# A change to a kernel

A Trainium2 kernel in raw Bass. Each change is traced through the code before it is run; then its result is given, and at the end why.

## The inputs

From the reference program:

~~~python
D_MODEL = 1024
BATCH = 1
SEQ = 256
DEPTH = 2
D_MIX = D_MODEL
DN_HEADS = 4
DN_HEAD_DIM = 128
DN_WIDTH = DN_HEADS * DN_HEAD_DIM
DN_CONV = 4
CHUNK = 64
SC_WIDTH = D_MIX - DN_WIDTH
SC_GROUPS = 4
SC_GROUP_DIM = SC_WIDTH // SC_GROUPS
SC_CONV = 3
D_FF = ((8 * D_MODEL + 3 * 256 - 1) // (3 * 256)) * 256
W_IN_COLS = 4 * DN_WIDTH + 2 * DN_HEADS + 3 * SC_WIDTH
EPS = 1e-6
GRID_W = 64
CTX_LEN = 256
HEAD_DIM = 128
N_HEADS = D_MODEL // HEAD_DIM
N_KV_HEADS = N_HEADS // 4
Q_GROUP = N_HEADS // N_KV_HEADS
Q_BLOCK = 128
ATTN_SCALE = HEAD_DIM ** -0.5
ROPE_THETA = 10000.0
ROPE_PAIRS = HEAD_DIM // 4
CONV_WIDTH = 31
CONV_CH = D_MODEL
POOL_WINDOWS = (2, 4, 8, 16)
POOL_GROUPS = len(POOL_WINDOWS)
POOL_CH = D_MODEL
POOL_GROUP_CH = POOL_CH // POOL_GROUPS
N_BRANCH = 3
D_FF_2 = 2816
FFN_CONV_WIDTH = 3
N_MOD = 6
ATTN_W = N_HEADS * HEAD_DIM
KV_W = N_KV_HEADS * HEAD_DIM
Q_END = ATTN_W
K_END = Q_END + KV_W
V_END = K_END + KV_W
CONV_END = V_END + 2 * CONV_CH
def setup_inputs(seed=0):
    out = dict(first_inputs(seed))
    for name, value in second_inputs(seed + 1).items():
        if name != "x":
            out[name + "_2"] = value
    return out
def setup_inputs(seed=0):
    import zlib
    import numpy as np
    out = dict(_drawn_inputs(seed))
    spreads = {}
    factors = {'dn_norm_g': 5.152,
     'sc_norm_g': 3.256,
     'norm2_g': 3.066,
     'final_norm_g': 2.856,
     'ctx_2': 8.0,
     'c_ctx_2': 4.547,
     'b_ada_2': 5.207,
     'b_in_2': 8.0,
     'q_gain_2': 8.0,
     'k_gain_2': 8.0,
     'conv_dw_b_2': 8.0,
     'conv_ln_g_2': 61.652,
     'conv_ln_b_2': 64.0,
     'conv_pw_b_2': 45.429,
     'pool_scale_2': 7.33,
     'b_out_2': 32.426,
     'ffn_dw_b_2': 23.899}
    for name, (base, spread) in spreads.items():
        noise = np.random.default_rng([zlib.crc32(name.encode()), seed]).standard_normal(out[name].shape)
        drawn = base * np.exp(spread * noise) if base else spread * noise
        out[name] = jnp.asarray(drawn.astype(out[name].dtype))
    for name, factor in factors.items():
        out[name] = (out[name] * factor).astype(out[name].dtype)
    return out
~~~

## The kernel

This version passes the check below. Parts that the changes do not touch are left out, as marked.

~~~python
from contextlib import ExitStack
import concourse.bass as bass
from concourse import mybir
import numpy as np
F32 = mybir.dt.float32
ALU = mybir.AluOpType
ACT = mybir.ActivationFunctionType
AX = mybir.AxisListType
P = 128
D = 1024
KD = D // P
SEQ = 256
CTX = 256
TOK = SEQ + CTX
DEPTH = 2
EPS = 1e-6
LN_EPS = 1e-5
HEADS = 4
CONV = 4
SC_CONV = 3
D_FF = 2816
KF = D_FF // P
W_IN_COLS = 3592
B_AT, SC_AT = 2048, 2056
NE = 2 * HEADS
N_HEADS, KV_HEADS = 8, 2
CW = 31
CPAD = CW // 2
POOLS = (2, 4, 8, 16)
PPAD = max(POOLS) // 2
D_IN = 7680
Q_AT, CONV_AT, GATE_AT, POOL_AT, MIX_AT = 0, 1536, 2560, 3584, 4608
ATTN_SCALE = P ** -0.5
ALPHA = (2 * DEPTH) ** 0.25
GRID_W = 64
ROPE_THETA = 10000.0
N_MOD = 6
PC = 256
SLOTS = 6
BANKS = 4
N_ADA = N_MOD * D // PC
ADA_BANKS = 3
KPARTS = ((0, 8), (8, 8), (16, 6))
P1_BA, P1_QKV, P1_Z, P1_GC, P1_HV, P1_GB, P1_ADA, P1_OUT, P1_FFN, P1_DOWN, P1_ALL = (
    0, 2, 8, 10, 12, 14, 16, 40, 44, 66, 78)
C1_QKV, C1_Z, C1_GC, C1_HV, C1_GB, C1_OUT, C1_FFN, C1_DOWN, C1_ALL = 0, 12, 16, 20, 24, 28, 36, 80, 88
P2_CONV, P2_QKV, P2_POOL, P2_G0, P2_PMIX, P2_G2, P2_PW, P2_G1, P2_OUT, P2_FFN, P2_DOWN, P2_ALL = (
    0, 8, 14, 18, 22, 26, 30, 34, 38, 42, 64, 76)
C2_CONV, C2_QKV, C2_POOL, C2_G0, C2_PMIX, C2_G2, C2_PW, C2_G1, C2_OUT, C2_FFN, C2_DOWN, C2_ALL = (
    0, 16, 28, 36, 44, 52, 60, 68, 76, 84, 128, 136)
P2_AT, C2_AT = DEPTH * P1_ALL, DEPTH * C1_ALL
assert P1_ALL % SLOTS == 0 and C1_ALL % BANKS == 0 and C2_ALL % BANKS == 0
N1_IN, N1_L2, N1_MIX, N1_FFN, N1_ALL = 0, 1, 2, 3, 4
N_FINAL = DEPTH * N1_ALL
V1 = {}
for _name, _n in (("norm1", 8), ("dnw", 48), ("scw", 12), ("dng", 1), ("scg", 4), ("norm2", 8),
                  ("alog", 4), ("dtb", 4), ("ada", 48)):
    V1[_name] = sum(n for _, n in V1.values()), _n
V1_N = sum(n for _, n in V1.values())
V2 = {}
for _name, _n in (("bin", 60), ("qg", 1), ("kg", 1), ("cw", CW * KD), ("cb", 8), ("clg", 8),
                  ("clb", 8), ("pwb", 8), ("psc", 8), ("bout", 8), ("l1g", 8), ("l1b", 8), ("l2g", 8),
                  ("l2b", 8), ("fw", 3 * KF), ("fb", KF)):
    V2[_name] = sum(n for _, n in V2.values()), _n
V2_N = sum(n for _, n in V2.values())
LEVELS = 7
TAB = {}
for _name, _n in (("ident", P), ("upper", P), ("cap", P), ("level", LEVELS * P), ("perm", P), ("cos", SEQ),
                  ("sin", SEQ), ("cnt", len(POOLS) * SEQ), ("one", 1), ("inv_d", 1), ("inv_p", 1), ("eps", 1),
                  ("ln_eps", 1)):
    TAB[_name] = sum(n for _, n in TAB.values()), _n
TAB_N = sum(n for _, n in TAB.values())
def tables():
    m, c = np.meshgrid(np.arange(P), np.arange(P), indexing="ij")
    t = np.arange(SEQ)
    out = {"ident": (m == c), "upper": (m <= c), "cap": np.where(m <= c, 0.0, -3e38)}
    out["level"] = np.concatenate(
        [(m // (2 << s) == c // (2 << s)) & (m % (2 << s) < (1 << s)) & (c % (2 << s) >= (1 << s))
         for s in range(LEVELS)], axis=1)
    half = (c // 32) % 2
    out["perm"] = np.where((half == 0) & (m == c + 32), -1.0, 0.0) + np.where((half == 1) & (m == c - 32), 1.0, 0.0)
    pairs = P // 4
    inv = np.float32(ROPE_THETA) ** (-np.arange(pairs, dtype=np.float32) / np.float32(pairs))
    row, col = (t // GRID_W).astype(np.float32), (t % GRID_W).astype(np.float32)
    ang = np.stack([np.outer(inv, row), np.outer(inv, col)]).astype(np.float32)
    ang = np.repeat(ang[:, None], 2, axis=1).reshape(P, SEQ)
    out["cos"], out["sin"] = np.cos(ang), np.sin(ang)
    cnt = np.stack([np.clip(t - w // 2 + w, 0, SEQ) - np.clip(t - w // 2, 0, SEQ) for w in POOLS])
    out["cnt"] = np.broadcast_to((1.0 / cnt).reshape(1, -1), (P, len(POOLS) * SEQ))
    for name, v in (("one", 1.0), ("inv_d", 1.0 / D), ("inv_p", 1.0 / P), ("eps", EPS), ("ln_eps", LN_EPS)):
        out[name] = np.full((P, 1), v)
    return np.concatenate([out[n].astype(np.float32) for n in TAB], axis=1)
class Order:
    def __init__(self, eng, sem):
        self.eng, self.sem, self.base, self.n, self.outer = eng, sem, 0, 0, []
    def __call__(self, ins):
        self.n += 1
        ins.then_inc(self.sem, 1)
    def wait(self):
        self.eng.wait_ge(self.sem, self.base + self.n)
    def enter(self, i, steps, first=0):
        self.outer.append((self.base, self.n, steps))
        self.base = i * steps + (self.base - first * steps)
    def leave(self, turns):
        base, n, steps = self.outer.pop()
        assert self.n - n == steps, ("steps of a turn", self.n - n, steps)
        self.base, self.n = base, n + steps * turns
def flat(v):
    return v.rearrange("p a b -> p (a b)")
def build(nc, x, ctx_in, cond, vec1, vec_final, vec2, tabs, w_in, w_out, w_gate, w_up, w_down,
          w_ada, w_in2, w_pool, w_pw, w_out2, w_up2, w_down2, out):
    with ExitStack() as ctx:
        def sb(name, cols):
            return ctx.enter_context(nc.sbuf_tensor(name, [P, cols], F32))
        def sem(name):
            return ctx.enter_context(nc.semaphore(name))
        W = sb("W", SLOTS * KD * PC)[:, :].rearrange("p (s k n) -> p s k n", s=SLOTS, k=KD)
        X = sb("X", KD * TOK)[:, :].rearrange("p (k t) -> p k t", k=KD)
        Hn = sb("Hn", KD * TOK)[:, :].rearrange("p (k t) -> p k t", k=KD)
# ... lines 120 to 127 left out
        ARENA = 28100
        arena = sb("arena", ARENA)
        ps = ctx.enter_context(nc.psum_tensor("ps", [P, 8, 512], F32))
        at = [0]
        def take(*dims):
            n = int(np.prod(dims))
            v = arena[:, at[0]:at[0] + n]
            at[0] += n
            assert at[0] <= ARENA, at[0]
            if len(dims) == 2:
                v = v.rearrange("p (a b) -> p a b", b=dims[1])
            if len(dims) == 3:
                v = v.rearrange("p (a b c) -> p a b c", b=dims[1], c=dims[2])
            return v
        def T(name, i=0, n=None):
            a, m = TAB[name]
            return tab[:, a + i:a + i + (n or m)]
        def v1(name, i=0, n=1):
            return p1[:, V1[name][0] + i:V1[name][0] + i + n]
        def v2(L, name, i=0, n=1):
            return p2[:, bass.ds(L * V2_N + V2[name][0] + i, n)]
        ident = T("ident")
        def ada_rows(jj):
            return xpad[0:2, jj % 12, CONV - 1:]
# ... lines 152 to 155 left out
        DT = take(NE, P)
        AT = take(NE, P)
# ... lines 158 to 168 left out
        M = take(NE, P)
        MT = take(NE, P)
        Y = take(NE, P)
# ... lines 172 to 192 left out
        GATES = 3
# ... lines 194 to 207 left out
        vec1_loaded, ctx_loaded = sem("vec1_loaded"), sem("ctx_loaded")
        panel_loaded = [sem(f"panel_loaded{s}") for s in range(SLOTS)]
        panels_done = sem("panels_done")
        drained = [sem(f"drained{b}") for b in range(BANKS)]
        act_order, dve_order, pool_order = sem("act_order"), sem("dve_order"), sem("pool_order")
        squares_ready, sums_ready, root_ready, scale_ready, spread_ready = (
# ... lines 214 to 227 left out
        def done(l, j):
            return l * P1_ALL + (SLOTS + j + 1)
        def out_of(l, c):
            return l * (C1_ALL // BANKS) + (c // BANKS + 2)
        def done2(L, j):
            return P2_AT + L * P2_ALL + SLOTS + j + 1
        def out_of2(L, c):
            return (C2_AT + L * C2_ALL + c) // BANKS + 2
        def rows(w, k0=0, n=KD):
            return w.rearrange("(k p) n -> p k n", p=P)[:, k0:k0 + n, :]
# ... lines 238 to 244 left out
        def width(L):
            return TOK if L == 0 else SEQ
        def streams(v, L):
            return v.rearrange("p (s t) -> p s t", t=SEQ)
        def mod(L, m, k, s):
            a = ((L * N_MOD + m) * KD + k) * 2 + s
            return mods[:, a:a + 1]
        def qk_tiles(L):
            return [(c, t) for c in range(10) for t in range(width(L) // P if c < N_HEADS else TOK // P)]
        def items(L):
            return [(h, t, 0 if t < 2 else SEQ, TOK if t < 2 else CTX) for h in range(N_HEADS) for t in range(width(L) // P)]
        def items_before(L):
            return sum(len(items(n)) for n in range(L))
        O_BANKS = (3, 7)
# ... lines 259 to 267 left out
                def put(j, src):
                    load(at_ + j, at_ + j, src)
                def four(j, first):
                    for n in range(4):
                        put(j + n, wi[:, :, first + n * PC:first + (n + 1) * PC])
# ... lines 273 to 300 left out
        def pool_second(pool):
# ... lines 302 to 304 left out
            for L in range(DEPTH):
                S = width(L) // SEQ
                pool.wait_ge(drained[3], out_of2(L, -1))
                for buf, pad in ((cbuf, CPAD), (pbuf, PPAD)):
                    for a in (0, pad + SEQ):
# ... lines 310 to 312 left out
                for c in range(KD):
                    g = c // 2
                    pool.wait_ge(drained[c % BANKS], out_of2(L, C2_POOL + c))
                    w, size = pbuf[:, c, 0:S, :], 1
                    for n in range(g + 1):
# ... lines 318 to 327 left out
        def act_second(act, order, squares, root):
            def chunk(L, j, c, n):
                act.wait_ge(panels_done, done2(L, j))
                return ps[:, c % BANKS, 0:n]
            for L in range(DEPTH):
                n_tok = width(L)
                S = n_tok // SEQ
                for j in range(4):
                    for c in range(2):
                        src = chunk(L, P2_CONV + 2 * j + 1, 2 + c, n_tok)
                        if j:
                            act.wait_ge(drained[c], out_of2(L, C2_CONV + 4 * (j - 1) + c))
                        act.activation(sg[:, c, 0:n_tok], src, ACT.Sigmoid, bias=v2(L, "bin", 20 + 2 * j + c)).then_inc(drained[2 + c], 1)
                for c in range(12):
                    n = n_tok if c < N_HEADS else TOK
                    dst = qk[:, c, 0:n] if c < 10 else vT[:, c - 10, 0:n]
                    act.activation(dst, chunk(L, P2_QKV + c // 2, c, n), ACT.Identity, bias=v2(L, "bin", c)).then_inc(drained[c % BANKS], 1)
                act.wait_ge(drained[1], out_of2(L, C2_QKV + 9))
                squares(pooled[:, :, 0:n_tok], qk[:, 0:N_HEADS, 0:n_tok])
                squares(ksq, qk[:, N_HEADS:10, :])
                act.wait_ge(pads_ready, 4 * L + 4)
                for c in range(KD):
                    src = streams(chunk(L, P2_POOL + c // 2, c, n_tok), L)
                    act.activation(pbuf[:, c, 0:S, PPAD:PPAD + SEQ], src, ACT.Identity, bias=v2(L, "bin", 28 + c)).then_inc(drained[c % BANKS], 1)
                act.wait_ge(v_turned, L + 1)
                act.activation(flat(vt2), flat(ps[:, 4:6, :]), ACT.Copy).then_inc(v_ready, 1)
                root([SUM2 + S_ALL * L + S_QK], len(qk_tiles(L)))
                todo, a0 = items(L), items_before(L)
                def exp(i):
                    act.wait_ge(max_ready, a0 + i + 1)
                    if i >= 2:
                        act.wait_ge(turn_mm, a0 + i - 1)
                    n = todo[i][3]
                    act.activation(prob[:, i % 2, 0:n], ps[:, 4 + i % 2, 0:n], ACT.Exp, bias=stat[:, 1, i % 4:i % 4 + 1], scale=ATTN_SCALE,
                                   accum_out=stat[:, 2, i % 4:i % 4 + 1]).then_inc(exp_ready, 1)
                def output(i):
                    h, t, _, _ = todo[i]
                    act.wait_ge(o_mm, a0 + i + 1)
                    act.activation(qk[:, h, t * P:(t + 1) * P], ps[:, O_BANKS[i % 2], 0:P], ACT.Copy).then_inc(attn_ready, 1)
# ... lines 367 to 378 left out
                def gates(j, c0, first, nth):
                    for c in range(KD):
                        src = chunk(L, j + c // 2, c0 + c, n_tok)
                        g = 24 * L + KD * nth + c
                        if g >= GATES:
                            act.wait_ge(gated, g - GATES + 1)
                        act.activation(sg[:, g % GATES, 0:n_tok], src, ACT.Sigmoid, bias=v2(L, "bin", first + c)).then_inc(drained[c % BANKS], 1)
                gates(P2_G0, C2_G0, 36, 0)
                for c in range(KD):
                    src = streams(chunk(L, P2_PMIX + c // 2, c, n_tok), L)
                    act.activation(pbuf[:, c, 0:S, PPAD:PPAD + SEQ], src, ACT.Copy, scale=v2(L, "psc", c)).then_inc(drained[c % BANKS], 1)
                gates(P2_G2, C2_G2, 52, 1)
                def variance(nth, s_at, src):
                    act.wait_ge(centred, 3 * L + nth + 1)
                    for k in range(2):
                        squares(pooled[:, 4 * k:4 * k + 4, 0:n_tok], src[:, 4 * k:4 * k + 4, 0:n_tok])
                    root([SUM2 + S_ALL * L + s_at + 1], n_tok // P, "ln_eps")
# ... lines 396 to 399 left out
                for c in range(KD):
                    src = streams(chunk(L, P2_PW + c // 2, c, n_tok), L)
                    act.activation(cbuf[:, c, 0:S, CPAD:CPAD + SEQ], src, ACT.Identity, bias=v2(L, "pwb", c)).then_inc(drained[c % BANKS], 1)
                gates(P2_G1, C2_G1, 44, 2)
                variance(1, S_LN1, X)
# ... lines 405 to 413 left out
        def dve_second(dve, order, invert):
            def chunk(L, j, c, n):
                dve.wait_ge(panels_done, done2(L, j))
                return ps[:, c % BANKS, 0:n]
            dve.sem_inc(aconv_ready, 2)
            for L in range(DEPTH):
                n_tok = width(L)
                S = n_tok // SEQ
# ... lines 422 to 434 left out
                def modulate(n_streams, m):
                    for k in range(KD):
                        for s in range(n_streams):
                            ins = dve.tensor_scalar(Hn[:, k, lo_(s):hi_(s)], X[:, k, lo_(s):hi_(s)], mod(L, m + 1, k, s), mod(L, m, k, s),
                                                    ALU.mult, ALU.add)
                    ins.then_inc(h2_ready, 1)
# ... lines 441 to 445 left out
                for j in range(4):
                    for c in range(2):
                        dve.wait_ge(drained[2 + c], out_of2(L, C2_CONV + 4 * j + 2 + c))
                        k = 2 * j + c
                        dve.scalar_tensor_tensor(out=cbuf[:, k, 0:S, CPAD:CPAD + SEQ], in0=streams(ps[:, c, 0:n_tok], L), scalar=v2(L, "bin", 12 + k),
                                                 in1=streams(sg[:, c, 0:n_tok], L), op0=ALU.add, op1=ALU.mult).then_inc(drained[c], 1)
                dve.wait_ge(drained[1], out_of2(L, C2_CONV + 13))
                dve.wait_ge(pads_ready, 4 * L + 4)
                def depthwise(first, end):
# ... lines 455 to 483 left out
                def maximum(i):
                    s, n = i % 4, todo[i][3]
                    dve.wait_ge(score_mm, a0 + i + 1)
                    order(dve.tensor_reduce(stat[:, 0, s:s + 1], ps[:, 4 + i % 2, 0:n], AX.X, ALU.max))
                    order.wait()
                    dve.tensor_scalar(stat[:, 1, s:s + 1], stat[:, 0, s:s + 1], -ATTN_SCALE, None, ALU.mult).then_inc(max_ready, 1)
# ... lines 490 to 499 left out
                for c in range(KD):
                    g = 24 * L + c
                    dve.wait_ge(drained[c % BANKS], out_of2(L, C2_G0 + c))
                    dve.tensor_tensor(qk[:, c, 0:n_tok], qk[:, c, 0:n_tok], sg[:, g % GATES, 0:n_tok], ALU.mult).then_inc(gated, 1)
                def add_branch(nth, c0, branch):
                    for c in range(KD):
                        g = 24 * L + KD * nth + c
                        dve.wait_ge(drained[c % BANKS], out_of2(L, c0 + c))
                        v = streams(sg[:, g % GATES, 0:n_tok], L)
                        order(dve.tensor_tensor(v, v, branch(c), ALU.mult))
                        order.wait()
                        if g >= KD:
                            dve.wait_ge(gated, g - KD + 1)
                        dve.tensor_tensor(qk[:, c, 0:n_tok], qk[:, c, 0:n_tok], sg[:, g % GATES, 0:n_tok], ALU.add).then_inc(gated, 1)
                depthwise(3, 4)
                dve.drain().then_inc(dw_ready, 1)
                add_branch(1, C2_G2, lambda c: pbuf[:, c, 0:S, PPAD:PPAD + SEQ])
                def centre(nth, s_at, sp_at, src):
                    dve.wait_ge(sums_ready, SUM2 + S_ALL * L + s_at + 1)
                    dve.tensor_copy(scales[:, 0:tiles], ps[:, 7, 0:tiles]).then_inc(scale_ready, 1)
                    dve.wait_ge(spread_ready, SP2 + SP_ALL * L + sp_at + 1)
                    for k in range(KD):
                        ins = dve.tensor_tensor(src[:, k, 0:n_tok], src[:, k, 0:n_tok], ps[:, 4, 0:n_tok], ALU.subtract)
                    ins.then_inc(centred, 1)
                    dve.wait_ge(centred, 3 * L + nth + 1)
                    invert([SUM2 + R_ALL * L + R_CONV + nth], tiles)
                    dve.wait_ge(spread_ready, SP2 + SP_ALL * L + sp_at + 2)
                def layer_norm(nth, s_at, sp_at, gain, bias):
                    centre(nth, s_at, sp_at, X)
                    for k in range(KD):
                        order(dve.tensor_tensor(X[:, k, 0:n_tok], X[:, k, 0:n_tok], ps[:, 5, 0:n_tok], ALU.mult))
                    order.wait()
                    for k in range(KD):
                        order(dve.tensor_scalar(X[:, k, 0:n_tok], X[:, k, 0:n_tok], v2(L, gain, k), v2(L, bias, k), ALU.mult, ALU.add))
                    order.wait()
                def add_gated(j, step, c0, m):
                    for c in range(KD):
                        v = chunk(L, j + c // 2 * step, c0 + c, n_tok)
                        for s in range(S):
                            ins = dve.scalar_tensor_tensor(out=X[:, c, lo_(s):hi_(s)], in0=v[:, lo_(s):hi_(s)], scalar=mod(L, m, c, s),
                                                           in1=X[:, c, lo_(s):hi_(s)], op0=ALU.mult, op1=ALU.add)
                        ins.then_inc(drained[c % BANKS], 1)
                    dve.wait_ge(drained[3], out_of2(L, c0 + 7))
                centre(0, S_CONV, 10, co)
                for k in range(KD):
                    ins = dve.tensor_tensor(co[:, k, 0:n_tok], co[:, k, 0:n_tok], ps[:, 5, 0:n_tok], ALU.mult)
                ins.then_inc(lnorm_ready, 1)
                add_branch(2, C2_G1, lambda c: cbuf[:, c, 0:S, CPAD:CPAD + SEQ])
                add_gated(P2_OUT, 1, C2_OUT, 2)
                layer_norm(1, S_LN1, 12, "l1g", "l1b")
                modulate(S, 3)
                order(dve.memset(abuf[:, :, :, 0:1], 0.0))
                order(dve.memset(abuf[:, :, :, 1 + SEQ:2 + SEQ], 0.0))
                dve.wait_ge(h2_ready, 2 * L + 2)
                order(dve.tensor_scalar(X[:, :, 0:n_tok], X[:, :, 0:n_tok], ALPHA, None, ALU.mult))
                order.wait()
                with dve.Fori(0, KF // 2) as i:
                    order.enter(i, 4)
                    for j in range(3):
                        for c in range(2):
                            src, acc = abuf[:, c, 0:S, j:j + SEQ], streams(sg[:, c, 0:n_tok], L)
                            w = v2(L, "fw", 2 * i + (j * KF + c))
                            if j == 0:
                                dve.wait_ge(drained[c], i + out_of2(L, C2_FFN + c))
                                dve.wait_ge(drained[2 + c], i + out_of2(L, C2_FFN - BANKS + 2 + c))
                                order(dve.tensor_scalar(acc, src, w, v2(L, "fb", 2 * i + c), ALU.mult, ALU.add))
                            else:
                                ins = dve.scalar_tensor_tensor(out=acc, in0=src, scalar=w, in1=acc, op0=ALU.mult, op1=ALU.add)
                                if j == 1:
                                    order(ins)
                                else:
                                    ins.then_inc(aconv_ready, 1)
                        if j < 2:
                            order.wait()
                    for c in range(2):
                        dve.wait_ge(asilu_ready, 2 * i + (2 * (KF // 2) * L + c + 1))
                        dve.wait_ge(panels_done, 2 * i + done2(L, P2_FFN + 1))
                        dve.tensor_tensor(flat(hid2[:, bass.ds(2 * i + c, 1), 0:n_tok]), sg[:, c, 0:n_tok], ps[:, 2 + c, 0:n_tok],
                                          ALU.mult).then_inc(drained[2 + c], 1)
                    order.leave(KF // 2)
                add_gated(P2_DOWN + 2, 3, C2_DOWN, 5)
                layer_norm(2, S_LN2, 14, "l2g", "l2b")
                dve.drain().then_inc(x2_ready, 1)
        def pe_second(pe, sums, spread, panel):
            for L in range(DEPTH):
                n_tok = width(L)
                tiles = n_tok // P
                a_p = P2_AT + L * P2_ALL
                def panel2(j, c, rhs, n=n_tok, turn=0, turn_c=0, **more):
                    panel(a_p + j, turn * 16 + 16 * ((a_p + j) // SLOTS + 1), [turn_c + out_of2(L, c + m - BANKS) for m in range(2)], c,
                          lambda k: rhs[:, k, 0:n], n, **more)
                def four(j, c, rhs):
                    for m in range(4):
                        panel2(j + m, c + 2 * m, rhs)
                def sums2(s_at, src, n=tiles):
                    sums([[src[:, k, t * P:(t + 1) * P] for k in range(KD)] for t in range(n)], T("inv_d"))
                def layer_norm(s_at, src, squares_at):
                    sums2(s_at, src)
                    pe.wait_ge(scale_ready, SUM2 + S_ALL * L + s_at + 1)
                    spread(4, 0, tiles)
                    pe.wait_ge(squares_ready, SQ2 + SQ_ALL * L + squares_at)
                    sums2(s_at + 1, pooled)
                    pe.wait_ge(scale_ready, SUM2 + S_ALL * L + s_at + 2)
                    spread(5, 0, tiles)
                pe.wait_ge(h2_ready, 2 * L + 1)
                for j in range(8):
                    panel2(P2_CONV + j, C2_CONV + 2 * j, Hn)
                for j in range(6):
                    panel2(P2_QKV + j, C2_QKV + 2 * j, Hn, n_tok if j < 4 else TOK)
                four(P2_POOL, C2_POOL, Hn)
                pe.wait_ge(drained[3], out_of2(L, C2_QKV + 11))
                for t in range(4):
                    for v in range(KV_HEADS):
                        e = KV_HEADS * t + v
                        last = pe.transpose(ps[:, 4 + e // 4, e % 4 * P:(e % 4 + 1) * P], vT[:, v, t * P:(t + 1) * P], ident)
                last.then_inc(v_turned, 1)
                pe.wait_ge(squares_ready, SQ2 + SQ_ALL * L + 2)
                cells = qk_tiles(L)
                sums([[(pooled[:, c, :] if c < N_HEADS else ksq[:, c - N_HEADS, :])[:, t * P:(t + 1) * P]] for c, t in cells], T("inv_p"))
                pe.wait_ge(scale_ready, SUM2 + S_ALL * L + S_QK + 1)
                pe.wait_ge(v_ready, L + 1)
                def norm_spread(c):
                    spread(4 + c % 3, cells.index((c, 0)), sum(m == c for m, _ in cells))
                for c in range(3):
                    norm_spread(c)
                for c in range(10):
                    pe.wait_ge(rotated, 10 * L + c + 1)
                    pe.matmul(ps[:, 4 + c % 3, 0:SEQ], T("perm"), qk[:, c, 0:SEQ], start=True, stop=True).then_inc(perm_ready, 1)
                    if c + 3 < 10:
                        pe.wait_ge(rope_done, 10 * L + c + 1)
                        norm_spread(c + 3)
                pe.wait_ge(rope_done, 10 * L + 10)
                pe.wait_ge(drained[3], out_of2(L, C2_POOL + 7))
                todo, a0 = items(L), items_before(L)
                def score(i):
                    h, t, k0, n = todo[i]
                    if i >= 2:
                        pe.wait_ge(exp_ready, a0 + i - 1)
                    pe.matmul(ps[:, 4 + i % 2, 0:n], qk[:, h, t * P:(t + 1) * P], qk[:, N_HEADS + h // (N_HEADS // KV_HEADS), k0:k0 + n],
                              start=True, stop=True).then_inc(score_mm, 1)
                score(0)
                score(1)
                for i, (h, t, k0, n) in enumerate(todo):
                    kv = h // (N_HEADS // KV_HEADS)
                    pe.wait_ge(prob_ready, a0 + i + 1)
                    if i:
                        pe.wait_ge(probT_ready, a0 + i)
                    for m in range(n // P):
                        last = pe.transpose(ps[:, 6, m * P:(m + 1) * P], prob[:, i % 2, m * P:(m + 1) * P], ident)
                    last.then_inc(turn_mm, 1)
                    if i + 2 < len(todo):
                        score(i + 2)
                    pe.wait_ge(probT_ready, a0 + i + 1)
                    if i >= 2:
                        pe.wait_ge(attn_ready, a0 + i - 1)
                    for m in range(n // P):
                        last = pe.matmul(ps[:, O_BANKS[i % 2], 0:P], vt2[:, k0 // P + m, kv * P:(kv + 1) * P], probT[:, i % 2, m * P:(m + 1) * P],
                                         start=(m == 0), stop=(m == n // P - 1))
                    last.then_inc(o_mm, 1)
                pe.wait_ge(attn_ready, a0 + len(todo))
                four(P2_G0, C2_G0, Hn)
                pe.wait_ge(pooled_ready, KD * (L + 1))
                for j in range(4):
                    panel2(P2_PMIX + j, C2_PMIX + 2 * j, pooled[:, 2 * j:2 * j + 2, :], part=(0, 2), k_all=2)
                four(P2_G2, C2_G2, Hn)
                pe.wait_ge(dw_ready, L + 1)
                layer_norm(S_CONV, co, 4)
                pe.wait_ge(lsilu_ready, KD * (L + 1))
                four(P2_PW, C2_PW, co)
                four(P2_G1, C2_G1, Hn)
                pe.wait_ge(gated, 24 * (L + 1))
                four(P2_OUT, C2_OUT, qk)
                pe.wait_ge(drained[3], out_of2(L, C2_OUT + 7))
                layer_norm(S_LN1, X, 6)
                with pe.Fori(0, 3) as i:
                    pe.wait_ge(h2_ready, 2 * L + 2)
                    for j in range(6):
                        panel2(P2_FFN + j, C2_FFN + 2 * j, Hn, turn=i, turn_c=3 * i)
                for j in range(18, 22):
                    panel2(P2_FFN + j, C2_FFN + 2 * j, Hn)
                with pe.Fori(0, 2) as i:
                    pe.wait_ge(drained[3], out_of2(L, C2_FFN + 43))
                    for j in range(6):
                        panel2(P2_DOWN + j, C2_DOWN + j // 3 * 2, hid2, turn=i, turn_c=i, part=KPARTS[j % 3], k_all=KF)
                pe.wait_ge(drained[3], out_of2(L, C2_DOWN + 7))
                layer_norm(S_LN2, X, 8)
        @block.sync
        def _(sp):
            sp.dma_start(X1, x).then_inc(loaded, 16)
            sp.dma_start(tab[:, :], tabs).then_inc(loaded, 16)
            sp.sem_inc(panels_done, SLOTS)
            for b in range(BANKS):
                sp.sem_inc(drained[b], 1)
            def load(panel, j, src, waited=False):
                s = j % SLOTS
                if not waited:
                    sp.wait_ge(panels_done, panel + 1)
                sp.dma_start(W[:, s, 0:src.shape[1], 0:src.shape[2]], src).then_inc(panel_loaded[s], 16)
            with sp.Fori(0, DEPTH) as l:
# ... lines 699 to 730 left out
        def _(pool):
# ... lines 732 to 734 left out
            with pool.Fori(0, DEPTH) as l:
                pool.wait_ge(drained[3], out_of(l, -1))
                pool.dma_start(p1[:, :], vec1[l]).then_inc(vec1_loaded, 16)
                pool.wait_ge(at_ready, l + 1)
# ... lines 739 to 746 left out
        def _(act):
            order = Order(act, act_order)
            act.wait_ge(loaded, 32)
            def squares(dst, src):
                act.activation(dst, src, ACT.Square).then_inc(squares_ready, 1)
            def root(nth, n, eps="eps"):
                act.wait_ge(sums_ready, nth[0] + 1)
                act.activation(roots[:, 0:n], ps[:, 7, 0:n], ACT.Sqrt, bias=T(eps)).then_inc(root_ready, 1)
            def evacuate(l, j, c, dst, func=ACT.Copy):
                act.wait_ge(panels_done, done(l, j))
                act.activation(dst, ps[:, c % BANKS, 0:SEQ], func).then_inc(drained[c % BANKS], 1)
            def ada(l, jj):
                act.wait_ge(panels_done, done(l, P1_ADA + jj))
                if jj >= 12:
                    act.wait_ge(ada_turned, N_ADA * l + (jj - 11))
                act.activation(ada_rows(jj), ps[0:2, jj % ADA_BANKS, 0:PC], ACT.Copy).then_inc(ada_out, 1)
            act.wait_ge(cond_loaded, 16)
            act.activation(cnd, cnd, ACT.Silu).then_inc(cond_ready, 1)
            with act.Fori(0, DEPTH) as l:
                order.enter(l, 5)
                norm = l * N1_ALL
                act.wait_ge(drained[3], out_of(l, -1))
                for k in range(2):
                    squares(sq1[:, 4 * k:4 * k + 4, :], X1[:, 4 * k:4 * k + 4, :])
# ... lines 771 to 831 left out
                root([norm + N1_MIX], 16)
                act.wait_ge(drained[3], out_of(l, C1_OUT + 7))
                for k in range(2):
                    squares(sq1[:, 4 * k:4 * k + 4, :], X1[:, 4 * k:4 * k + 4, :])
                root([norm + N1_FFN], 2)
                with act.Fori(0, KF // 2) as i:
                    for c in range(2):
                        act.wait_ge(panels_done, done(l, P1_FFN) + 2 * i)
                        act.wait_ge(drained[2 + c], out_of(l, C1_FFN - BANKS + 2 + c) + i)
                        act.activation(gs1[:, c, :], ps[:, c, 0:SEQ], ACT.Silu).then_inc(drained[c], 1)
                order.leave(DEPTH)
            act.wait_ge(drained[3], out_of(DEPTH - 1, C1_DOWN + 7))
            for k in range(2):
                squares(sq1[:, 4 * k:4 * k + 4, :], X1[:, 4 * k:4 * k + 4, :])
# ... lines 846 to 849 left out
        def _(dve):
            order = Order(dve, dve_order)
            def invert(nth, n):
                dve.wait_ge(root_ready, nth[0] + 1)
                dve.reciprocal(scales[:, 0:n], roots[:, 0:n]).then_inc(scale_ready, 1)
            def chunk(l, j, c):
                dve.wait_ge(panels_done, done(l, j))
                return ps[:, c % BANKS, 0:SEQ]
            def normalise(norm, spreads, gain, dst):
                invert([norm], 2)
                dve.wait_ge(spread_ready, spreads)
                for k in range(KD):
                    dve.scalar_tensor_tensor(out=dst[:, k, :], in0=X1[:, k, :], scalar=gain(k), in1=ps[:, 4, 0:SEQ],
                                             op0=ALU.mult, op1=ALU.mult).then_inc(h_ready, 1)
            def tiles(v):
                return v.rearrange("p (n h) -> p n h", n=2)
# ... lines 866 to 868 left out
            with dve.Fori(0, DEPTH) as l:
# ... lines 870 to 884 left out
                for c0 in range(0, 12, 2):
                    for j in range(CONV):
                        for c in range(c0, c0 + 2):
                            w = v1("dnw", j * 12 + c)
                            src = xpad[:, c, j:j + SEQ]
                            if j == 0:
                                dve.wait_ge(drained[c % BANKS], out_of(l, C1_QKV + c))
                                order(dve.tensor_scalar(qkv[:, c, :], src, w, None, ALU.mult))
                            else:
# ... lines 894 to 907 left out
                for c in range(4):
                    dve.wait_ge(drained[c], out_of(l, C1_GC + c))
                    dve.tensor_tensor(spad[:, c, SC_CONV - 1:], chunk(l, P1_HV + c // 2, C1_HV + c), gc[:, c, :], ALU.mult).then_inc(drained[c], 1)
                dve.wait_ge(turned, 2 * l + 2)
# ... lines 912 to 929 left out
                dve.tensor_tensor(flat(qkT), flat(ps[:, 6:8, :]), flat(DT), ALU.mult)
                dve.wait_ge(drained[3], out_of(l, C1_HV + 3))
                for j in range(SC_CONV):
                    for c in range(4):
# ... lines 934 to 941 left out
                for c in range(4):
                    dve.wait_ge(drained[c], out_of(l, C1_GB + c))
                    dve.tensor_tensor(ysc[:, c, :], ysc[:, c, :], gb[:, c, :], ALU.mult).then_inc(y_ready, 1)
                dve.wait_ge(blocks_ready, l * LEVELS + 1)
# ... lines 946 to 953 left out
                for h in range(HEADS):
                    order(dve.tensor_scalar(kbg[:, h, :], ktok[:, HEADS + h, :], bge[:, HEADS + h:HEADS + h + 1], None, ALU.mult))
                    order(dve.tensor_scalar(kdec[:, h, :], ktok[:, h, :], DT[:, h, P - 1:P], None, ALU.mult))
                dve.tensor_tensor(qdec, qdec, qkv[:, 0:HEADS, P:SEQ], ALU.mult).then_inc(keys_ready, 1)
                for s in range(1, LEVELS):
                    dve.wait_ge(inv_mm, l * (2 * LEVELS - 1) + (2 * s + 1))
                    if s < LEVELS - 1:
                        if s == 1:
                            dve.wait_ge(inv_turned, l + 1)
                        else:
                            dve.wait_ge(inv_m, l * LEVELS + s)
                        dve.tensor_tensor(flat(M), flat(M), flat(ps[:, 6:8, :]), ALU.subtract)
                    dve.tensor_tensor(flat(MT), flat(MT), flat(ps[:, 4:6, :]), ALU.subtract).then_inc(inv_m, 1)
                invert([norm + N1_MIX], 16)
                dve.wait_ge(ada_turned, N_ADA * l + N_ADA)
                dve.tensor_tensor(mods[:, bass.ds(l * (N_MOD * KD * 2), N_MOD * KD * 2)].rearrange("p (k c) -> p k c", c=2),
                                  ps[:, 3, 0:N_MOD * KD * 2].rearrange("p (k c) -> p k c", c=2),
                                  v1("ada", 0, N_MOD * KD).unsqueeze(2).to_broadcast([P, N_MOD * KD, 2]),
                                  ALU.add).then_inc(mods_ready, 1)
                for i in range(2):
                    dve.wait_ge(spread_ready, l * 6 + 4 + i)
                    for h in range(HEADS):
                        ins = dve.scalar_tensor_tensor(out=mix1[:, 4 * i + h, :], in0=(odn, ysc)[i][:, h, :],
                                                       scalar=v1("dng") if i == 0 else v1("scg", h),
                                                       in1=ps[:, 4 + 2 * i + h // 2, h % 2 * SEQ:(h % 2 + 1) * SEQ],
                                                       op0=ALU.mult, op1=ALU.mult)
                        order(ins)
                order.wait()
                dve.wait_ge(drained[3], out_of(l, C1_Z + 3))
                dve.tensor_tensor(mix1[:, 0:4, :], mix1[:, 0:4, :], zs, ALU.mult).then_inc(mix_ready, 1)
                for c in range(KD):
                    v = chunk(l, P1_OUT + c // 2, C1_OUT + c)
                    dve.tensor_tensor(X1[:, c, :], X1[:, c, :], v, ALU.add).then_inc(drained[c % BANKS], 1)
                normalise(norm + N1_FFN, l * 6 + 6, lambda k: v1("norm2", k), H1)
                with dve.Fori(0, KF // 2) as i:
                    for c in range(2):
                        dve.wait_ge(drained[c], out_of(l, C1_FFN + c) + i)
                        dve.wait_ge(panels_done, done(l, P1_FFN + 1) + 2 * i)
                        dve.tensor_tensor(hid1[:, bass.ds(2 * i + c, 1), :].rearrange("p a t -> p (a t)"), gs1[:, c, :],
                                          ps[:, 2 + c, 0:SEQ], ALU.mult).then_inc(drained[2 + c], 1)
                for c in range(KD):
                    v = chunk(l, P1_DOWN + 2 + c // 2 * 3, C1_DOWN + c)
                    dve.tensor_tensor(X1[:, c, :], X1[:, c, :], v, ALU.add).then_inc(drained[c % BANKS], 1)
                order.leave(DEPTH)
            dve.wait_ge(vec2_loaded, 32)
            normalise(N_FINAL, 6 * DEPTH + 1, lambda k: pf[:, k:k + 1], X1)
            dve_second(dve, order, invert)
        @block.tensor
        def _(pe):
            def sums(lhs, weight):
                for i, parts in enumerate(lhs):
                    for n, part in enumerate(parts):
                        last = pe.matmul(ps[:, 7, i:i + 1], part, weight, start=(n == 0), stop=(n == len(parts) - 1))
                last.then_inc(sums_ready, 1)
            def spread(bank, first, n):
                for i in range(n):
                    last = pe.matmul(ps[:, bank + i // 4, i % 4 * P:(i % 4 + 1) * P],
                                     scales[:, first + i:first + i + 1].to_broadcast([P, P]), ident, start=True, stop=True)
                last.then_inc(spread_ready, 1)
            def norm_of_x(norm, squared):
                pe.wait_ge(squares_ready, squared)
                sums([[sq1[:, k, t * P:(t + 1) * P] for k in range(KD)] for t in range(2)], T("inv_d"))
                pe.wait_ge(scale_ready, norm + 1)
                spread(4, 0, 2)
            def panel(j, loads, frees, c, rhs, n_tok, part=(0, KD), k_all=KD):
                s = j % SLOTS
                k0, kn = part
                pe.wait_ge(panel_loaded[s], loads)
                for n in range(2):
                    b = (c + n) % BANKS
                    if k0 == 0:
                        pe.wait_ge(drained[b], frees[n])
                    for k in range(kn):
                        last = pe.matmul(ps[:, b, 0:n_tok], W[:, s, k, n * P:(n + 1) * P], rhs(k0 + k),
                                         start=(k0 + k == 0), stop=(k0 + k == k_all - 1))
                last.then_inc(panels_done, 1)
            def loads1(l, j):
                return l * (16 * P1_ALL // SLOTS) + 16 * (j // SLOTS + 1)
            def panel1(l, j, c, rhs, turn=0, **more):
                turn_c = more.pop("turn_c", 0)
                panel(j, loads1(l, j) + 16 * turn, [out_of(l, c + n - BANKS) + turn_c for n in range(2)], c,
                      lambda k: rhs[:, k, 0:SEQ], SEQ, **more)
            def problems(bank, lhs, rhs):
                for e in range(NE):
                    last = pe.matmul(ps[:, bank + e // 4, e % 4 * P:(e % 4 + 1) * P], lhs(e), rhs(e), start=True, stop=True)
                return last
            def heads(bank, *products):
                for h in range(HEADS):
                    for n, (lhs, rhs) in enumerate(products):
                        last = pe.matmul(ps[:, bank, h * P:(h + 1) * P], lhs(h), rhs(h), start=(n == 0), stop=(n == len(products) - 1))
                return last
            def ada_columns(l, jj):
                for n in range(2):
                    c = 2 * (2 * jj + n)
                    last = pe.matmul(ps[:, 3, c:c + 2], ada_rows(jj)[:, n * P:(n + 1) * P], ident[0:2, 0:2], start=True, stop=True)
                last.then_inc(ada_turned, 1)
            def ada(l, jj):
                j = P1_ADA + jj
                s = j % SLOTS
                pe.wait_ge(panel_loaded[s], loads1(l, j))
                if jj >= ADA_BANKS:
                    pe.wait_ge(ada_out, N_ADA * l + (jj - ADA_BANKS + 1))
                    ada_columns(l, jj - ADA_BANKS)
                for k in range(KD):
                    last = pe.matmul(ps[0:2, jj % ADA_BANKS, 0:PC], cnd[:, k, :], W[:, s, k, :], start=(k == 0), stop=(k == KD - 1))
                last.then_inc(panels_done, 1)
            def tile_of(v, first):
                return lambda e: v[:, first + e % HEADS, e // HEADS * P:(e // HEADS + 1) * P]
            pe.wait_ge(loaded, 32)
            pe.wait_ge(cond_ready, 1)
            with pe.Fori(0, DEPTH) as l:
                norm = l * N1_ALL
                norm_of_x(norm + N1_IN, 8 * l + 2)
                pe.wait_ge(h_ready, 16 * l + 8)
                for j in range(2):
                    pe.wait_ge(panel_loaded[P1_BA + j], loads1(l, P1_BA + j))
                    for k in range(KD // 2):
                        last = pe.matmul(ps[0:NE, 5, 0:SEQ], W[:, P1_BA + j, k, 0:NE], H1[:, KD // 2 * j + k, :],
                                         start=(j == 0 and k == 0), stop=(j == 1 and k == KD // 2 - 1))
                    last.then_inc(panels_done, 1)
                for j in range(2):
                    panel1(l, P1_QKV + j, C1_QKV + 2 * j, H1)
                pe.wait_ge(ba_out, l + 1)
                for t in range(2):
                    last = pe.matmul(ps[:, 6, NE * t:NE * (t + 1)], ba_rows[:, t * P:(t + 1) * P], ident[0:NE, 0:NE], start=True, stop=True)
                last.then_inc(ba_turned, 1)
                for j in range(2, 8):
                    panel1(l, P1_QKV + j, C1_QKV + 2 * j, H1)
                pe.wait_ge(squares_ready, 8 * l + 4)
                sums([[sq1[:, c, t * P:(t + 1) * P]] for c in range(8) for t in range(2)], T("one"))
                for j in range(2):
                    panel1(l, P1_GC + j, C1_GC + 2 * j, H1)
                pe.wait_ge(scale_ready, norm + (N1_L2 + 1))
                spread(4, 0, 8)
                spread(6, 8, 8)
                for j in range(2):
                    panel1(l, P1_HV + j, C1_HV + 2 * j, H1)
                pe.wait_ge(qk_ready, 2 * l + 2)
                pe.wait_ge(silu_ready, 12 * l + 12)
                for bank, first in ((4, HEADS), (6, 2 * HEADS)):
                    src = tile_of(qkv, first)
                    for e in range(NE):
                        last = pe.transpose(ps[:, bank + e // 4, e % 4 * P:(e % 4 + 1) * P], src(e), ident)
                    last.then_inc(turned, 1)
                for j in range(2):
                    panel1(l, P1_GB + j, C1_GB + 2 * j, H1)
                pe.wait_ge(g_ready, l + 1)
                pe.wait_ge(vtok_ready, l + 1)
                pe.matmul(ps[:, 6, 0:NE], T("upper"), glog, start=True, stop=True).then_inc(cum_ready, 1)
                pe.wait_ge(ktok_ready, l + 1)
                problems(4, lambda e: glog[:, e:e + 1].to_broadcast([P, P]), lambda e: T("upper")).then_inc(cum_ready, 1)
                for b in range(BANKS):
                    pe.wait_ge(drained[b], out_of(l, C1_GB + b))
                for jj in range(2):
                    ada(l, jj)
                pe.wait_ge(diff_ready, l + 1)
                problems(6, tile_of(qkv, HEADS), tile_of(qkv, HEADS)).then_inc(kk_ready, 1)
                ada(l, 2)
                pe.wait_ge(exps_ready, l + 1)
                problems(4, lambda e: beta[:, e:e + 1].to_broadcast([P, P]), lambda e: ident).then_inc(kk_ready, 1)
                ada(l, 3)
# ... lines 1115 to 1123 left out
                for s in range(1, LEVELS):
                    B = Bt[:, s % 2, :].rearrange("p (e c) -> p e c", e=NE)
# ... lines 1126 to 1168 left out
                with pe.Fori(0, 3) as i:
                    pe.wait_ge(h_ready, 16 * l + 16)
                    for j in range(6):
                        panel1(l, P1_FFN + j, C1_FFN + 2 * j, H1, turn=i, turn_c=3 * i)
                for j in range(18, 22):
                    panel1(l, P1_FFN + j, C1_FFN + 2 * j, H1)
                with pe.Fori(0, 2) as i:
                    pe.wait_ge(drained[3], out_of(l, C1_FFN + 43))
                    for j in range(6):
                        panel1(l, P1_DOWN + j, C1_DOWN + j // 3 * 2, hid1, turn=i, turn_c=i, part=KPARTS[j % 3], k_all=KF)
            norm_of_x(N_FINAL, 8 * DEPTH + 2)
            pe_second(pe, sums, spread, panel)
def kernel(**inputs):
    import concourse.bacc as bacc
    from concourse.bass_utils import run_bass_kernel_spmd
    a = {n: np.asarray(v) for n, v in inputs.items()}
    def columns(v):
        return np.ascontiguousarray(v.reshape(-1, P).T)
    def layers(pack):
        return np.stack([np.concatenate(pack(l), axis=1) for l in range(DEPTH)])
    def every(v):
        return np.broadcast_to(v[None, :], (P, v.shape[0]))
    def tokens(v):
        return np.ascontiguousarray(v[0].reshape(-1, KD, P).transpose(2, 1, 0))
# ... lines 1193 to 1206 left out
    args = {n: nc.dram_tensor(n, v.shape, F32, kind="ExternalInput").ap() for n, v in arrays.items()}
    out = nc.dram_tensor("out", (P, KD, SEQ), F32, kind="ExternalOutput").ap()
# ... lines 1209 to 1212 left out
~~~

## The check

Each version is built for the chip and then run in the instruction-level simulator with its race detector on. The run must end, and the outputs must be finite and agree with the reference within bounds. A version can fail by a data race, a semaphore race, a deadlock, NaN or inf, wrong values, a read of memory that it has not written, or a refusal by the build. The simulator fills memory that was never written with NaN and refuses most reads of bytes that still belong to an earlier tile.

## Change 1, to the kernel above

~~~diff
--- before.py
+++ after.py
@@ -36,7 +36,7 @@
 ROPE_THETA = 10000.0
 N_MOD = 6
 PC = 256
-SLOTS = 6
+SLOTS = 2
 BANKS = 4
 N_ADA = N_MOD * D // PC
 ADA_BANKS = 3
~~~

### Trace

1. The diff has one hunk: `SLOTS = 6` becomes `SLOTS = 2`. It alters `W` (`SLOTS * KD * PC` columns), the list `panel_loaded`, the start value of `panels_done`, `done`, `done2`, `loads1`, the count in `panel2`, and every `j % SLOTS`. No PSUM bank or instruction shape changes.

2. Does the module still build? `P1_ALL % SLOTS` is 78 % 2 = 0, and the two `BANKS` asserts are untouched. `W` falls from 12288 to 4096 columns per partition, so space shrinks. The direct use `W[:, P1_BA + j, ...]` with j = 0, 1 names slots 0 and 1, which exist. This closes.

3. Is the loader still safe? `sp.sem_inc(panels_done, SLOTS)` starts the count at 2, and `load` waits for `panels_done >= panel + 1`. For panel 2 that needs 3, meaning panel 0 has been consumed, and slot 0 is panel 0's slot. For panel 50 it needs 51, so panels 0 to 48 are done, and 48 is slot 0's last user. The write-after-read side therefore scales. The loops in lines 699 to 730, and any call with `waited=True`, are left out and not guessed at.

4. Do the consumers of `panels_done` scale? `done(0, 44)` is 2 + 45 = 47, the start value 2 plus 45 finished panels. `done2(0, 0)` is 156 + 3 = 159, again 2 plus 157. Both fit the new start value.

5. Could two slots deadlock? PE consumes in panel order: BA 0 to 1, QKV and Z 2 to 9, GC, HV, GB up to 15, ADA 16 on, OUT 40, FFN 44, DOWN 66. Load p needs panel p-2 done, and in `panel` PE waits only for the panel's own load plus bank drains. No cycle appears in the printed lines.

6. Are straight-line load counts right? `loads1(0, j)` is 16 * (j // 2 + 1). Panel 0 gives 16 on `panel_loaded[0]`; panel 2 gives 32; panel 44 gives 16 * 23 = 368, since slot 0 has received panels 0, 2, ..., 44, which is 23 loads. For l = 1 the added term is 16 * 78 // 2 = 624, equal to 39 loads per slot. All exact.

7. Are counts inside the FFN loop right? PE runs `with pe.Fori(0, 3) as i:` with six panels a turn, and `panel1` passes `loads1(l, j) + 16 * turn`. With six slots, one turn gave each slot one load, so 16 a turn was exact. With two slots, six panels give each slot three loads, so each turn needs 48. First trip, i = 0: panel 44 waits 368, panel 46 waits 384, panel 48 waits 400; exact. Second trip, i = 1, j = 0: the panel consumed is 50, slot 0, and its load is the 26th, 416. The wait is 368 + 16 = 384, already met by panel 46's load. Last trip, i = 2, panel 56 needs 29 loads, 464, and waits only 400.

8. Does another wait order panel 50's read behind its DMA? In `panel`, the remaining wait is `drained[b] >= frees[n]`; those increments come from ACT and DVE work on earlier FFN panels' results. `h2_ready` and `h_ready` do not concern `W`. SP issues the load of panel 50 after panel 48 finishes, while PE goes on through 49 and then reads `W[:, 0, k, ...]`. No increment from that DMA reaches PE before the read. The Trainium skill's DMA page says the completion semaphore at its full count is what shows the data has landed; the value 384 speaks of an older transfer. So the DMA write of slot 0 and the matmul read are unordered.

9. Do the other loops share it? The DOWN loop uses `turn=i` with the same 16: panel 72 needs 16 * 37 = 592 and waits 16 * 34 + 16 = 560. `panel2` has `turn * 16` too. Panels 62 to 65 carry turn 0 and are exact again.

10. Weighing: nothing printed refuses the build or hangs, since the wrong waits are too low rather than too high. Reading a stale panel could also give wrong values, but the bytes were written earlier, so neither NaN nor an unwritten read leads. The missing order in layer 0's FFN loop at i = 1 exists on every schedule, and the race detector should meet it before any output is compared. The forecast is a data race on `W` between the panel DMA and PE.

Verdict before the run: it fails with a data race (chance of passing: 3 in 100).

### Result

The version failed with a data race.

~~~text
RaceCondition: Single-core race (core 0)
READ(W) without proper synchronization with prior op WRITE(W) that updates panel_loaded0 to 416, but this READ only waited on panel_loaded0 >= 400. The prior op is SDMA packets on HWDGE queue of SP (qSPDynamicHW) engines 0,1,2,3,4,5,6,7,8,9,10,11,12,13,14,15 (#52 on engine 0).
Prior Instruction I-352 :  SP DMACopy out=[dt.float32@W_set:[[4096, 128], [256, 8], [1, 256]], R64[SP_bcreg0_lo:SP_bcreg0_hi]] in=[dt.float32@w_gate_set:R[SP_tmp_350][[2816, 128], [360448, 8], [1, 256]], R64[SP_bcreg0_lo:SP_bcreg0_hi]] queue=qSPDynamicHW mode=Copy oob_is_err=True cce_op=AluOpType.bypass single_packet=False ant_dge_precooked=True  update:S[panel_loaded0]+=16
Current Instruction I-7602 :  PE Matmult wait:S[drained0]>=R[PE_tmp_7599] out=[dt.float32@ps_set:[[4096, 128], [1, 256]]] in=[dt.float32@Hn_set:[[4096, 128], [1, 256]], dt.float32@W_set:[[4096, 128], [1, 128]]] start_tensor_calc=True stop_tensor_calc=False tile_size=(128, 128) tile_position=(0, 0) 
~~~

## Trying a fix

Step 7 of the trace found this fault, and step 9 spread it. The message's 416 is panel 50's load of slot 0; its 400 is the wait of panel 48 in the trip before. The factor 16 per turn must become 48 in both `panel1` and `panel2`.

~~~diff
--- before.py
+++ after.py
@@ -587,5 +587,5 @@
                 a_p = P2_AT + L * P2_ALL
                 def panel2(j, c, rhs, n=n_tok, turn=0, turn_c=0, **more):
-                    panel(a_p + j, turn * 16 + 16 * ((a_p + j) // SLOTS + 1), [turn_c + out_of2(L, c + m - BANKS) for m in range(2)], c,
+                    panel(a_p + j, turn * (16 * 6 // SLOTS) + 16 * ((a_p + j) // SLOTS + 1), [turn_c + out_of2(L, c + m - BANKS) for m in range(2)], c,
                           lambda k: rhs[:, k, 0:n], n, **more)
                 def four(j, c, rhs):
@@ -1032,5 +1032,5 @@
             def panel1(l, j, c, rhs, turn=0, **more):
                 turn_c = more.pop("turn_c", 0)
-                panel(j, loads1(l, j) + 16 * turn, [out_of(l, c + n - BANKS) + turn_c for n in range(2)], c,
+                panel(j, loads1(l, j) + 16 * 6 // SLOTS * turn, [out_of(l, c + n - BANKS) + turn_c for n in range(2)], c,
                       lambda k: rhs[:, k, 0:SEQ], SEQ, **more)
             def problems(bank, lhs, rhs):
~~~

Each turn of the four PE loops consumes six panels, three per slot, so 48 per turn makes the waits exact: panel 50 waits 416, panel 56 waits 464, panel 72 waits 592. The straight panels keep turn 0. Two slots still hold the live panels and no space is added. The remaining risk lies in the left-out loader loops, where a load with `waited=True` may rest on a distance of six slots. The down projection and the second block have not yet been reached. Chance of passing: 77 in 100.

The patched version passed the check.

The run confirms that the two counts are enough under this check, down projection and second block included; the patched version was not run on a chip. It cures the fault and gives up nothing of the change, since `SLOTS` stays 2. The hunks ran together, so neither is proven alone. The forecast guessed at a risk in the left-out loader loops; the check found none there. The printed code shows no other place to mend.

## Why change 1 failed

The deciding rule is the code's own count: a wait on the load semaphore orders a read behind a DMA only where it asks for at least the value that this DMA brings, no other chain of waits does so here, and the Trainium skill's DMA page says that data has landed only at the full increment. With six slots, six panels a turn gave each slot one load, so 16 a turn was exact and protected these reads. On a chip a matmul could multiply by a stale or half-replaced panel, so harm is real.

The trace in hindsight. Step 7 decided it, and step 8 ruled out the other waits; only step 9 carried the fault to further loops. Recounted: panel 50 needs 416 and waits 384; panel 56 needs 29 loads, 464, and waits 400; step 9's panel 72 needs 592 and waits 560. All hold. The wait of 384 does not conflict with the message, since step 7 also lists the higher wait of panel 48.

Steps 2 to 6 agree with the printed 4096 row of `W` and with the patched version, whose pass settles the doubts over slot reuse and deadlock under the check. Step 3 set the left-out loader loops aside, and the verdict did not need them. The fault that step 9 finds in `panel2` was never shown by a run of its own; the patched version makes that step 48 as well.

To carry over. When the number of ring slots changes, recompute every per-turn step of the slots' load semaphores from the loads each slot receives in that turn, not only the expressions that name the slot constant; here `16 * turn` silently assumed six slots for six panels.
